# A change to a kernel

A Trainium2 kernel in raw Bass. Each change is traced through the code before it is run; then its result is given, and at the end why.

## The inputs

From the reference program:

~~~python
D_MODEL = 2048
BATCH = 1
SEQ = 256
DEPTH = 2
D_MIX = D_MODEL
HEAD_DIM = 128
N_HEADS_A = 8
N_HEADS_B = 8
D_A = N_HEADS_A * HEAD_DIM
D_B = N_HEADS_B * HEAD_DIM
IDX_HEADS = 16
IDX_DIM = 64
TOPK_MAX = 256
Q_BLOCK = 128
RET_CHUNK = 128
N_BUCKETS = 32
MAX_EXACT = 16
MAX_DISTANCE = 128
ROPE_BASE = 10000.0
EPS = 1e-6
IN_SIZES = (D_A, HEAD_DIM, HEAD_DIM, D_A, IDX_HEADS * IDX_DIM, IDX_DIM, IDX_HEADS, D_B, D_B, D_B, D_B)
N_IN = 2 * D_A + 2 * HEAD_DIM + IDX_HEADS * IDX_DIM + IDX_DIM + IDX_HEADS + 4 * D_B
DEPTH_2 = 1
PLE_DIM = 256
D_CONV = D_MODEL // 2
CONV_K = 3
D_REC = D_MODEL // 2
HG_HEAD_DIM = 128
HG_HEADS = D_REC // HG_HEAD_DIM
HG_VDIM = D_REC // HG_HEADS
CHUNK = 64
LB_FLOOR = 1e-30
IN_SPLITS = [D_CONV, D_CONV, D_CONV, D_CONV,
             D_REC, D_REC, D_REC, D_REC,
             D_MODEL, D_MODEL]
IN_COLS = sum(IN_SPLITS)
_drawn_inputs = setup_inputs
def setup_inputs(seed=0):
    out = dict(first_inputs(seed))
    for name, value in second_inputs(seed + 1).items():
        if name != "x":
            out[name + "_2"] = value
    return out
def setup_inputs(seed=0):
    import zlib
    import numpy as np
    out = dict(_drawn_inputs(seed))
    spreads = {}
    factors = {'q_norm_gain': 8.0,
     'k_norm_gain': 8.0,
     'ret_norm_gain': 4.968,
     'norm_mix_g_2': 4.236,
     'hg_norm_g_2': 64.0,
     'ple_norm_g_2': 64.0,
     'final_norm_g_2': 7.743,
     'p_2': 8.0,
     'w_ple_gate_2': 8.0,
     'w_ple_proj_2': 8.0}
    for name, (base, spread) in spreads.items():
        noise = np.random.default_rng([zlib.crc32(name.encode()), seed]).standard_normal(out[name].shape)
        drawn = base * np.exp(spread * noise) if base else spread * noise
        out[name] = __import__('jax').numpy.asarray(drawn.astype(out[name].dtype))
    for name, factor in factors.items():
        out[name] = (out[name] * factor).astype(out[name].dtype)
    return out
~~~

## The kernel

This version passes the check below. Parts that the changes do not touch are left out, as marked.

~~~python
from contextlib import ExitStack, contextmanager
import math
import numpy as np
import concourse.bass as bass
from concourse import mybir
F32 = mybir.dt.float32
F32R = mybir.dt.float32r
I32 = mybir.dt.int32
U8 = mybir.dt.uint8
ALU = mybir.AluOpType
ACT = mybir.ActivationFunctionType
AX = mybir.AxisListType.X
ds = bass.ds
P = 128
D = 2048
S = 256
M = S // P
KT = D // P
DEPTH = 2
HD = 128
NH = 8
# ... lines 22 to 24 left out
NB = 32
# ... lines 26 to 28 left out
CH = 512
# ... lines 30 to 40 left out
N_IN = GB + DA
NCH = N_IN // CH
# ... lines 43 to 45 left out
C_MASK = C_ID + P
C_INV = C_MASK + 2 * P
# ... lines 48 to 50 left out
C_EPS = C_B + NB
C_HPI = C_EPS + 1
C_PW = C_HPI + 1
C_N = C_PW + 2
V1 = {"b_mod": (0, 96), "norm_gain": (96, 32)}
V2, _at = {}, 0
for _n, _k in (("c", 16), ("norm_mix_g_2", 16), ("hg_norm_g_2", 8), ("ple_norm_g_2", 16), ("conv_w_2", 24),
               ("lb_param_2", 8), ("ret_norm_gain", 16), ("q_norm_gain", 2), ("k_norm_gain", 2)):
    V2[_n] = (_at, _k)
# ... lines 60 to 66 stand in the diff
def constants():
    k = np.zeros((P, C_N), np.float32)
    k[:, C_ID:C_ID + P] = np.eye(P)
    r = np.arange(P)
    k[:, C_MASK:C_MASK + P] = (r[None, :] >= r[:, None])
    k[:, C_MASK + P:C_MASK + 2 * P] = 1.0
    half = HD // 2
    k[:, C_INV:C_INV + half] = np.float32(10000.0) ** (-np.arange(half, dtype=np.float32) / np.float32(half))
    lg = np.log1p(-np.exp2(-5.0 - np.arange(NH)))
# ... lines 76 to 90 left out
class Seen:
    def __init__(self, eng, sem, start=0):
        self.eng, self.sem, self.n, self.i, self.per, self.base = eng, sem, start, None, 0, 0
    def next(self, more=1):
        self.n += more
        return self.n + self.base if self.i is None else self.i * self.per + (self.base + self.n)
    def skip(self, n):
        self.n += n
    def ahead(self, n):
        v = self.next(n)
        self.n -= n
        return v
# ... lines 103 to 113 left out
def build(nc, x, c, positions, rel_bias, norm_gain, w_mod, b_mod, w_in, q_norm_gain, k_norm_gain, ret_norm_gain,
# ... lines 115 to 117 left out
    with ctx:
        def sb(name, shape, dt=F32):
            return ctx.enter_context(nc.sbuf_tensor(name, shape, dt))
        def sem(name):
            return ctx.enter_context(nc.semaphore(name))
        xres = sb("xres", [P, M, D])
        ht_hi = sb("ht_hi", [P, KT, S], F32R)
        ht_lo = sb("ht_lo", [P, KT, S], F32R)
        proj = sb("proj", [P, M, 8192])
# ... lines 127 to 130 left out
        kst = sb("kst", [P, C_N])
        lvm = sb("lvm", [P, 5, P], U8)
        vcol = sb("vcol", [P, P + NV2])
        modc = sb("modc", [P, DEPTH * 48])
        acol = sb("acol", [P, DEPTH * KT])
        lbc = sb("lbc", [P, 3 * NH])
        cs = proj[:, 1, N_IN + 384:N_IN + 640].rearrange("p (a m d) -> p a m d", a=2, m=M)
# ... lines 138 to 140 left out
        st = sb("st", [P, 64])
# ... lines 142 to 146 left out
        eps = kst[:, C_EPS:C_EPS + 1]
# ... lines 148 to 158 left out
        pcol = proj[:, 1, 2562:2564]
        ang = proj[:, 1, 2564:2692].rearrange("p (m d) -> p m d", m=M)
        ang_n = proj[:, 1, 2692:2820].rearrange("p (m d) -> p m d", m=M)
        lb_t = proj[:, 1, 2820:2836].rearrange("p (a h) -> p a h", a=2)
        def one(ap, k):
            return ap[:, k:k + 1]
        def v1(n, i=0, k=1):
            return vcol[:, V1[n][0] + i:V1[n][0] + i + k]
        def v2(n, i=0, k=1):
            return vcol[:, P + V2[n][0] + i:P + V2[n][0] + i + k]
        bias = scr[:, 0:3072].rearrange("p (h k) -> p h k", h=NH)
# ... lines 170 to 200 left out
        def of_layer(l):
            return lambda k: (one(acol, l * KT + k), one(modc, l * 48 + k))
        def of_outputs(l):
            return lambda k: (None if k < NH else v2("ret_norm_gain", l * NH + k - NH), None)
        acc = ctx.enter_context(nc.psum_tensor("acc", [P, 2, M, CH], F32))
        tps = ctx.enter_context(nc.psum_tensor("tps", [P, 2, CH], F32))
# ... lines 207 to 209 left out
        s_x = sem("s_x")
# ... lines 211 to 220 left out
        acc_taken = sem("acc_taken")
        dve_link = sem("dve_link")
        dve_passed = sem("dve_passed")
        act_link = sem("act_link")
        pool_link = sem("pool_link")
        pool_passed = sem("pool_passed")
        mod_summed = sem("mod_summed")
        mod_taken = sem("mod_taken")
        gate_turned = sem("gate_turned")
        gate_rows = sem("gate_rows")
        gate_out = sem("gate_out")
        gate_bc = sem("gate_bc")
        onehot_ready = sem("onehot_ready")
        bias_product_ready = sem("bias_product_ready")
# ... lines 235 to 240 stand in the diff
        turned = sem("turned")
        turn_hi = sem("turn_hi")
        turn_lo = sem("turn_lo")
        proj_ready = sem("proj_ready")
        x_ready = sem("x_ready")
# ... lines 246 to 270 left out
        rot_done = sem("rot_done")
# ... lines 272 to 282 left out
        lb_exp = sem("lb_exp")
# ... lines 284 to 311 left out
        fin_ready = sem("fin_ready")
        s_out = sem("s_out")
        x_rows = x[0].rearrange("(m p) d -> p m d", p=P)
        out_rows = out[0].rearrange("(m p) d -> p m d", p=P)
# ... lines 316 to 327 left out
        REC, GATES, CONV = 4096, 8192, 0
# ... lines 329 to 331 left out
        def _(sp):
            free = Seen(sp, raw_read)
            sp.dma_start(vcol[0:96, 0:P], b_mod.rearrange("l (k p) -> (l k) p", p=P)).then_inc(s_vec, 16)
            sp.dma_start(vcol[96:128, 0:P], norm_gain.rearrange("l (k p) -> (l k) p", p=P)).then_inc(s_vec, 16)
            for name, ap in (("c", c), ("norm_mix_g_2", norm_mix_g_2), ("hg_norm_g_2", hg_norm_g_2),
# ... lines 337 to 340 left out
                sp.dma_start(xn[o:o + k, 0, 0, :], ap.rearrange("l (k p) -> (l k) p", p=P)).then_inc(s_vec, 16)
            o, k = V2["conv_w_2"]
            sp.dma_start(xn[o:o + k, 0, 0, :], conv_w_2[0].rearrange("t (k p) -> (t k) p", p=P)).then_inc(s_vec, 16)
            sp.dma_start(kst[:, :], consts).then_inc(s_const, 16)
            sp.dma_start(scr[:, 5376:6016], levels.rearrange("p n t -> p (n t)")).then_inc(s_const, 16)
            def pieces(src, col, n, width=CH, kts=4):
                for j in range(RAW):
                    sp.wait_ge(raw_read, free.next(2))
                    sp.dma_start(raw[:, j, 0:kts, 0:width], src(j, col, width)).then_inc(raw_landed[j], 16)
            def with_mod(src, col, mod, mod_col):
                for j in range(4):
                    for n, (w, at) in enumerate(((src, col), (mod, mod_col))):
                        slot = (2 * j + n) % RAW
                        sp.wait_ge(raw_read, free.next(2))
                        sp.dma_start(raw[:, slot, :, :], w(j, at, CH)).then_inc(raw_landed[slot], 16)
# ... lines 356 to 377 left out
            for col, n in W2_PARTS:
                with loop(sp, n, {free: 8}) as i:
                    pieces(full(wi2), col + i * CH, CH)
            with loop(sp, 4, {free: 8}) as i:
                pieces(two, i * CH, CH)
            with loop(sp, 4, {free: 8}) as i:
                pieces(full(wo2), i * CH, CH)
            with loop(sp, 4, {free: 8}) as i:
                pieces(full(wg2), i * CH, CH)
# ... lines 387 to 395 stand in the diff
            pe.sem_inc(turned, 2)
            pe.sem_inc(mod_summed, 2)
            pe.sem_inc(qn_turned, 2)
# ... lines 399 to 401 left out
            taken = Seen(pe, acc_taken)
            t_in, t_lo = Seen(pe, turn_in), Seen(pe, turn_lo)
            def gemm(turns, halves, group, width=CH, side=None, side_per=None, mods=0, drain=True,
                     turning=None):
# ... lines 406 to 412 left out
                def body(t, first):
                    for x, (slot, kts) in enumerate(halves):
                        buf = x // group % 2
                        if turning is not None and first and x < 8:
# ... lines 417 to 420 left out
                            if x == 7:
                                pe.wait_ge(turn_lo, t_lo.ahead(2))
                        if x % group == 0:
                            pe.wait_ge(acc_taken, taken.next())
# ... lines 425 to 441 left out
                if drain:
                    pe.wait_ge(acc_taken, taken.ahead(2))
# ... lines 444 to 469 left out
            m_taken = Seen(pe, mod_taken)
            def mod_sums(b):
                pe.wait_ge(mod_taken, m_taken.next())
# ... lines 473 to 500 left out
            def index_start(t, x, first):
                if x == 12:
                    pe.wait_ge(acc_taken, taken.ahead(1))
# ... lines 504 to 524 left out
            def heads(t, x, first):
                if first and x == 0:
                    pe.wait_ge(kt_ready, ktt.next())
                    pe.wait_ge(mod_taken, m_taken.ahead(1))
# ... lines 529 to 552 left out
            def retention(l, u):
                p, n = u // 6, u % 6
                for b in range(2):
                    h = 2 * p + b
                    if n == 0:
                        pe.wait_ge(rot_done, rd.next())
# ... lines 559 to 563 left out
                    if n == 2:
                        if p == 0:
                            pe.wait_ge(y_ready, yr.ahead(2))
# ... lines 567 to 571 left out
                    if n == 4:
                        pe.wait_ge(rst_ready, rs.next())
                        pe.wait_ge(acc_taken, 2 + (NCH + 1 + 4) * l + (12 if p < 2 else 13))
                        v = [proj[:, m, VB + h * HD:VB + (h + 1) * HD] for m in range(M)]
                        pe.matmul(sps[:, b, 0:P], rst[:, b, 0:P], v[0], start=True, stop=True)
                        pe.matmul(sps[:, b, P:S], rst[:, b, P:S], v[0], start=True, stop=False)
                        pe.matmul(sps[:, b, P:S], rst[:, b, S:S + P], v[1], start=False,
                                  stop=True).then_inc(ret_out, 1)
            for l in range(DEPTH):
                gemm(1, chunk_halves(2), 8, mods=2, turning=0)
                gemm(1, chunk_halves(2), 8, mods=2, side=index_start, drain=False)
                gemm(1, chunk_halves(2), 8, mods=2 * (l == 0), side=index, drain=False)
                gemm(1, chunk_halves(2), 8, mods=2 * (l == 0), side=sparse_keys, drain=False)
                gemm(2, chunk_halves(2), 8, side=heads, side_per={a: 4 for a in (qn, qtr, prb, ptr, yr)}, drain=False)
                gemm(1, chunk_halves(2), 8, side=lambda t, x, first: retention(l, x), drain=False)
                gemm(1, chunk_halves(1), 8, width=TAIL, side=lambda t, x, first: retention(l, 16 + x), drain=False)
                pe.wait_ge(mod_taken, m_taken.ahead(1))
                pe.wait_ge(acc_taken, taken.ahead(2))
                pe.transpose(tps[0:KT, 0, 0:P], modc[:, l * 48 + 32:l * 48 + 48], ident).then_inc(gate_turned, 1)
                pe.wait_ge(gate_rows, gt.next())
                pe.wait_ge(ret_taken, rt.ahead(2))
# ... lines 593 to 655 left out
            pe.wait_ge(cv_y, cy.ahead(2))
# ... lines 657 to 661 left out
            pe.wait_ge(turn_lo, t_lo.ahead(2))
            gemm(1, [(j, (0, 1)) for j in range(4)], 1)
        @block.scalar
        def _(act):
            act.sem_inc(acc_taken, 2)
# ... lines 667 to 672 left out
            act.dma_start(xres[:, :, :], x_rows).then_inc(s_x, 16)
# ... lines 674 to 677 left out
            def link(ins):
                ins.then_inc(act_link, 1)
                act.wait_ge(act_link, linked.next())
            linked = Seen(act, act_link)
            def split(turns, nh, group, width=CH, halves=2, evac=None, side=None, side_per=None, mods=0,
                      prior=None, flush=True, turning=None, scales=None):
                gb = nh // group
                def take(g, b):
                    act.wait_ge(split_used, results.next(group))
                    evac(g, b)
                def body(t, first):
                    for x in range(nh):
                        j = x // halves % RAW
                        if x // 8 < mods:
                            j = 2 * j % RAW
                            if x % halves == 0:
                                landed[j + 1].skip(16)
                        if x % halves == 0:
                            act.wait_ge(raw_landed[j], landed[j].next(16))
                        act.wait_ge(split_used, slot_free.next())
                        act.activation(w_hi[:, x % SPL, :, 0:width],
                                       raw[:, j, 2 * (x % halves):2 * (x % halves) + 2, 0:width],
                                       ACT.Copy).then_inc(hi_ready, 1)
                        if turning is not None and first and turning <= 2 * x < 16:
                            for k in (2 * x, 2 * x + 1):
                                turn_tile(k, *(scales(k) if scales else (None, None)))
                        if x % group == min(3, group - 1):
                            g = x // group - 1
                            if evac and not (first and x < group):
                                take(t * gb + g, g % 2)
                            if first and x < group and prior:
                                at, n = prior
                                act.wait_ge(split_used, results.next(8))
                                at(n, n % 2)
                        if side:
                            side(t, x, first)
                body(0, True)
                if turns > 1:
                    per = {slot_free: nh, results: nh if evac else 0, **(side_per or {})}
                    per.update({s: 16 * nh // (RAW * halves) + 16 * mods for s in landed})
                    with loop(act, turns - 1, per) as i:
                        body(i + 1, False)
                if not evac:
                    results.skip(turns * nh)
                elif flush:
                    take(turns * gb - 1, (turns * gb - 1) % 2)
            def turn_tile(k, scale, bias):
                act.wait_ge(turned, t_out.next())
                kw = {n: v for n, v in (("scale", scale), ("bias", bias)) if v is not None}
# ... lines 727 to 746 stand in the diff
                    act.wait_ge(onehot_ready, oh.next())
                if h % 4 == 0:
                    act.wait_ge(bias_added, added.next())
                r = act.activation(btmp[:, h // 4, h % 4, :], onehot[:, ds(bucket_at, 1), :].rearrange("p a k -> p (a k)"),
                                   ACT.Copy, scale=rbt[:, ds(bucket_at * NH + h, 1)])
                if h % 4 == 3:
                    r.then_inc(bias_product_ready, 1)
            act.wait_ge(s_rb, 16)
# ... lines 755 to 760 stand in the diff
            rr, ktn, qtn, dr = (Seen(act, s) for s in (sums_ready, k_turned, qi_turned, dots_ready))
            qnt, mx, pbt = Seen(act, qn_turned, 2), Seen(act, max_ready), Seen(act, probs_turned)
            rqt_t, rout, rvar = Seen(act, rqk_turned), Seen(act, ret_out), Seen(act, ret_var)
            gtu, grd, gout = Seen(act, gate_turned), Seen(act, gate_rows), Seen(act, gate_out)
            def bias_done():
                act.wait_ge(bias_added, 2 + 2 * NB)
            def to_proj(width=CH, func=ACT.Copy, base=0, step=CH, wait=None):
                def evac(g, b):
                    if wait:
                        wait()
                    act.activation(proj[:, :, ds(base + g * step, width)], acc[:, b, :, 0:width], func)\
# ... lines 772 to 782 stand in the diff
                        if x >= 8:
                            bias_beside(B_FIRST, B_A, x - 8, 24)
                def index_keys(t, x, first):
                    if l == 0:
                        bias_beside(B_FIRST, B_A, 8 + x, 24)
# ... lines 788 to 804 left out
                def norms(t, x, first):
# ... lines 806 to 809 left out
                    if x == 4 or x == 13:
                        a, z = (4, 9) if x == 4 else (0, 4)
                        act.wait_ge(sums_ready, rr.next())
                        act.activation(st[:, 24:42].rearrange("p (m h) -> p m h", m=M)[:, :, a:z],
                                       st[:, 4:22].rearrange("p (m h) -> p m h", m=M)[:, :, a:z],
                                       ACT.Sqrt, bias=eps, scale=1.0 / HD).then_inc(root_ready, 1)
                    if x == 8:
                        act.wait_ge(acc_taken, first_acc + 5)
                        act.activation(proj[:, :, GA:GA + DA], proj[:, :, GA:GA + DA], ACT.Silu).then_inc(ga_ready, 1)
                    if x == 14:
                        act.wait_ge(k_turned, ktn.next())
                        act.activation(ktile, tps[:, 0, S:2 * S], ACT.Copy, scale=v2("k_norm_gain", l)).then_inc(kt_ready, 1)
# ... lines 822 to 825 left out
                def heads(t, x, first):
# ... lines 827 to 834 left out
                    if n == 7:
                        for b in range(2):
                            act.wait_ge(max_ready, mx.next())
                            act.activation(lg[:, b, 0:P], lg[:, b, 0:P], ACT.Exp, bias=st[:, 44 + 2 * b:45 + 2 * b],
                                           accum_out=st[:, 48 + 2 * b:49 + 2 * b])
                            act.activation(lg[:, b, P:384], lg[:, b, P:384], ACT.Exp, bias=st[:, 45 + 2 * b:46 + 2 * b],
                                           accum_out=st[:, 49 + 2 * b:50 + 2 * b]).then_inc(probs_ready, 1)
                def retention(u):
# ... lines 843 to 847 left out
                    if u % 6 == 2 and u >= 8:
                        for b in range(2):
                            act.wait_ge(ret_out, rout.next())
                            for m in range(M):
                                q = C_QG + m * NH + 2 * (u // 6 - 1) + b
                                r = act.activation(ro[:, b, m, :], sps[:, b, m * P:(m + 1) * P], ACT.Copy,
                                                   scale=kst[:, q:q + 1])
                            r.then_inc(ret_taken, 1)
                    if u % 6 == 3 and u >= 9:
                        act.wait_ge(ret_var, rvar.next())
                        act.activation(st[:, 0:4], mv[:, :, 1], ACT.Sqrt, bias=eps).then_inc(ret_root, 1)
                down6, down4, down2 = (to_proj(base=a * CH, step=-CH) for a in (6, 4, 2))
                ends = to_proj(base=0, step=7 * CH)
                up8, up12 = to_proj(base=8 * CH, wait=bias_done if l == 0 else None), to_proj(base=12 * CH)
                split(1, 16, 8, evac=down6, mods=2, side=bias_a1, flush=False, turning=0, scales=of_layer(l))
                split(1, 16, 8, evac=down4, mods=2, side=index_keys, prior=(down6, 1), flush=False)
                split(1, 16, 8, evac=down2, mods=2 * (l == 0), side=index, prior=(down4, 1), flush=False)
                split(1, 16, 8, evac=ends, mods=2 * (l == 0), side=norms, prior=(down2, 1), flush=False)
                split(2, 16, 8, evac=up8, side=heads, side_per={qnt: 4, mx: 4, pbt: 4}, prior=(ends, 1), flush=False)
                probs_columns()
                split(1, 16, 8, evac=up12, side=lambda t, x, first: retention(x), prior=(up8, 3), flush=False)
                split(1, 8, 8, width=TAIL, evac=to_proj(TAIL, base=NCH * CH), side=lambda t, x, first: retention(16 + x),
# ... lines 870 to 873 left out
                act.activation(ttmp[0:KT, 0:P], tps[0:KT, 0, 0:P], ACT.Copy).then_inc(gate_rows, 1)
                act.wait_ge(gate_rows, grd.next())
                act.dma_start(gates[l * KT:(l + 1) * KT, :], ttmp[0:KT, 0:P]).then_inc(gate_out, 16)
                act.wait_ge(acc_taken, first_acc + NCH + 1)
                act.activation(proj[:, :, GB:GB + DA], proj[:, :, GB:GB + DA], ACT.Silu).then_inc(ga_ready, 1)
                def gate_rows_in(t, x, first):
                    if first and x == 4:
                        act.wait_ge(gate_out, gout.next(16))
# ... lines 882 to 889 stand in the diff
                act.wait_ge(hg_a, hga.next())
                act.activation(hax, tps[:, 0, 0:P], ACT.Copy).then_inc(hg_axr, 1)
            def hgrn_squares():
                act.wait_ge(hg_o, hgo.next())
                for m in range(M):
                    act.activation(hy[:, m, :], tps[:, 1, S + m * P:S + (m + 1) * P], ACT.Square,
                                   scale=HD ** -0.5, accum_out=st[:, m:m + 1]).then_inc(hg_ss, 1)
# ... lines 897 to 915 left out
            ngroups = 2 + DEPTH * (NCH + 1 + 4)
            for col, n in W2_PARTS:
                if col == CONV:
                    def evac(g, b):
                        act.activation(cg2[:, :, ds(g * CH, CH)], acc[:, b, :, :], ACT.Copy).then_inc(acc_taken, 1)
                else:
                    evac = to_proj(func=ACT.Sigmoid if col == GATES else ACT.Copy, base=4096 if col == GATES else 0)
# ... lines 923 to 926 left out
                else:
                    split(n // 2, 16, 8, evac=evac, turning=0 if col == REC else None,
                          scales=lambda k: (v2("norm_mix_g_2", k), None))
                ngroups += n
                if col == REC:
                    act.wait_ge(acc_taken, ngroups)
                    act.activation(proj[:, :, 0:1024], proj[:, :, 0:1024], ACT.Silu).then_inc(ga_ready, 1)
                    act.activation(proj[:, :, 3072:4096], proj[:, :, 3072:4096], ACT.Silu).then_inc(ga_ready, 1)
            act.wait_ge(acc_taken, ngroups)
# ... lines 936 to 946 left out
            split(4, 8, 4, turning=NH, scales=lambda k: (v2("hg_norm_g_2", k - NH), None))
            def last_inputs(t, x, first):
                if first and x == 8:
                    act.dma_start(proj[:, :, 6144:6400], p_2[0, 0].rearrange("(m p) d -> p m d", p=P))\
# ... lines 951 to 967 stand in the diff
            dve.sem_inc(mod_taken, 1)
            dve.sem_inc(turn_lo, 2)
            dve.sem_inc(dots_used, 2)
# ... lines 971 to 976 left out
            linked = Seen(dve, dve_link)
            def link(ins):
                ins.then_inc(dve_link, 1)
                dve.wait_ge(dve_link, linked.next())
# ... lines 981 to 983 left out
            def split(turns, nh, group, width=CH, halves=2, evac=None, side=None, side_per=None, mods=0,
# ... lines 985 to 989 left out
                def body(t, first):
                    for x in range(nh):
# ... lines 992 to 995 left out
                        dve.tensor_tensor(w_lo[:, x % SPL, :, 0:width],
                                          raw[:, j, 2 * (x % halves):2 * (x % halves) + 2, 0:width],
                                          w_hi[:, x % SPL, :, 0:width].bitcast(F32), ALU.subtract).then_inc(raw_read, 1)
# ... lines 999 to 1034 left out
            def turn_tile(k, scale, bias):
# ... lines 1036 to 1043 left out
                else:
                    r = dve.tensor_tensor(o, tps[:, b, 0:S], h, ALU.subtract)
                if bias is None:
                    t_lo.skip(1)
                r.then_inc(turn_lo, 1)
            dve.wait_ge(s_pos, 48)
            dve.wait_ge(s_const, 32)
            dve.tensor_copy(lvm[:, :, :], scr[:, 5376:6016].rearrange("p (n t) -> p n t", t=P))
# ... lines 1052 to 1072 stand in the diff
            link(dve.tensor_scalar(bucket, rel, 0.0, float(EXACT), ALU.max, ALU.min))
            for j in range(1, NB - EXACT):
                thr = math.ceil(EXACT * (MAXD / EXACT) ** (j / (NB - EXACT)))
                link(dve.scalar_tensor_tensor(bucket, rel, float(thr), bucket, ALU.is_ge, ALU.add))
# ... lines 1077 to 1089 stand in the diff
            mod_at = [8]
            def mod_piece(b, q, slot):
                if q == 0:
                    dve.wait_ge(mod_summed, m_free.next())
                dve.wait_ge(raw_landed[slot], m_land[slot].next(16))
                for u in range(2):
                    if q or u:
                        dve.wait_ge(raw_read, own.ahead(0))
                    for e in range(2):
# ... lines 1099 to 1101 left out
                        else:
                            r = dve.scalar_tensor_tensor(macc[:, b, e, :], raw[:, slot, 2 * u + e, :], v2("c", kt),
                                                         macc[:, b, e, :], ALU.mult, ALU.add)
                    r.then_inc(raw_read, 1)
                    own.skip(1)
            def mod_take(cm):
                dve.wait_ge(mod_summed, m_sum.next())
# ... lines 1109 to 1143 stand in the diff
                        dve.wait_ge(dots_used, du.next())
                        for m in range(M):
                            o = slice(0, P) if m == 0 else slice(P, 384)
                            w = WI + 2 * k + e
                            r = dve.scalar_tensor_tensor(idx[:, o], sps[:, e, o], proj[:, m, w:w + 1], idx[:, o],
                                                         ALU.mult, ALU.add)
                        r.then_inc(dots_used, 1)
                def index(t, x, first):
                    if x == 4:
                        dve.wait_ge(acc_taken, accs.next(3))
# ... lines 1154 to 1165 left out
                def scales(a, z):
                    dve.wait_ge(root_ready, root.next())
                    dve.reciprocal(st[:, 4:22].rearrange("p (m h) -> p m h", m=M)[:, :, a:z],
                                   st[:, 24:42].rearrange("p (m h) -> p m h", m=M)[:, :, a:z]).then_inc(rstd_ready, 1)
                tiles = [idx[:, 0:P], idx[:, P:384]]
                def norms_and_selection(t, x, first):
                    if x == 0 or x == 2:
                        index_sum(6 + x // 2)
                    if x == 2:
                        dve.wait_ge(dots_used, du.ahead(1))
                        dve.sem_inc(idx_ready, 1)
                    if x == 4:
                        dve.wait_ge(acc_taken, accs.next(3))
# ... lines 1179 to 1191 left out
                    if x == 13:
                        dve.wait_ge(acc_taken, accs.next())
# ... lines 1194 to 1219 left out
                def retention(u):
# ... lines 1221 to 1238 left out
                    if u % 6 == 4 and u >= 10:
                        dve.wait_ge(ret_root, rrt.next())
                        link(dve.reciprocal(st[:, 4:8], st[:, 0:4]))
                        for n in range(4):
                            col = VB + (2 * (u // 6 - 1) + n // 2) * HD
# ... lines 1244 to 1251 stand in the diff
                split(1, 16, 8, mods=mods, side=norms_and_selection, prior_mod=l == 0, keep_mod=l == 0)
                dve.wait_ge(ga_ready, gar.next())
                split(2, 16, 8, side=heads, side_per={sc: 4, lbr: 4, prb: 4, ho: 4, linked: 8}, prior_mod=l == 0)
                outputs(GA + 2 * HD)
                split(1, 16, 8, side=lambda t, x, first: retention(x))
                split(1, 8, 8, width=TAIL, side=lambda t, x, first: retention(16 + x))
# ... lines 1258 to 1261 left out
                def gated(g, b):
                    dve.wait_ge(gate_bc, 16 * (l + 1))
                    dve.wait_ge(x_ready, xfree.next())
                    dve.tensor_tensor(proj[:, 1, b * 1024:(b + 1) * 1024].rearrange("p (m n) -> p m n", m=M),
                                      acc[:, b, :, :],
                                      proj[:, 0, ds(g * CH, CH)].unsqueeze(1).broadcast_to([P, M, CH]),
                                      ALU.mult).then_inc(acc_taken, 1)
# ... lines 1269 to 1322 left out
            for col, n in W2_PARTS:
# ... lines 1324 to 1331 left out
                else:
                    split(n // 2, 16, 8, turning=0 if col == REC else None,
                          scales=lambda k: (v2("norm_mix_g_2", k), None))
# ... lines 1335 to 1337 left out
            with loop(dve, 4, {cuu: 2, chh: 2, cll: 2, linked: 6}) as i:
# ... lines 1339 to 1348 left out
                for b in range(2):
                    dve.wait_ge(cv_hi, chh.next())
                    at = ds(2 * i + b, 1)
                    dve.tensor_tensor(ht_lo[:, at, :].rearrange("p a t -> p (a t)"), ct[:, b, :],
                                      ht_hi[:, at, :].rearrange("p a t -> p (a t)").bitcast(F32),
                                      ALU.subtract).then_inc(cv_lo, 1)
            def merge(g, b):
                gt = proj[:, :, ds(4096 + b * 2048 + (g - b) * (CH // 2), CH)]
                dve.tensor_tensor(gt, acc[:, b, :, :], gt, ALU.mult).then_inc(acc_taken, 1)
            split(4, 8, 4, evac=merge, turning=NH, scales=lambda k: (v2("hg_norm_g_2", k - NH), None))
            def add_x(g, b):
                xs = xres[:, :, ds(g * CH, CH)]
                dve.tensor_tensor(xs, acc[:, b, :, :], xs, ALU.add).then_inc(acc_taken, 1)
            split(2, 16, 8, evac=add_x, turning=0)
            row_scale()
            accs.skip(8 + 4)
# ... lines 1365 to 1376 stand in the diff
                                         ALU.mult, ALU.mult).then_inc(fin_ready, 1)
        @block.gpsimd
        def _(pool):
            pool.sem_inc(x_ready, 2)
            pool.sem_inc(bias_added, 2)
            linked = Seen(pool, pool_link)
            def link(ins):
                ins.then_inc(pool_link, 1)
                pool.wait_ge(pool_link, linked.next())
            prod, badd = Seen(pool, bias_product_ready), Seen(pool, bias_added)
            def bias_sum(n):
                with loop(pool, n, {prod: 2, badd: 2}):
                    for b in range(2):
# ... lines 1390 to 1392 left out
                        pool.tensor_tensor(o, o, btmp[:, b, :, :], ALU.add).then_inc(bias_added, 1)
# ... lines 1394 to 1396 left out
            rstd, accs = Seen(pool, rstd_ready), Seen(pool, acc_taken, 2)
# ... lines 1398 to 1416 left out
            xs = Seen(pool, acc_taken, 2)
            for l in range(DEPTH):
                pool.wait_ge(rstd_ready, rstd.next())
# ... lines 1420 to 1422 left out
                pool.wait_ge(acc_taken, accs.next(3))
                pool.wait_ge(turned, xfree.ahead(2))
# ... lines 1425 to 1431 left out
                pool.wait_ge(acc_taken, accs.next(3))
                pool.wait_ge(rstd_ready, rstd.next())
# ... lines 1434 to 1440 left out
                pool.wait_ge(acc_taken, accs.next())
                pool.wait_ge(rstd_ready, rstd.next())
                pool.wait_ge(mb_ready, mbr.next(2))
                pool.wait_ge(k_turned, ktn.next(2))
                if l == 0:
                    pool.wait_ge(mod_taken, 1 + 16)
                with loop(pool, 2, {qnf: 4, lbf: 4}) as i:
                    for n in range(4):
                        h, b = i * -4 + (4 + n), n % 2
                        pool.wait_ge(qn_turned, qnf.next())
                        pool.tensor_tensor(xn[:, b, :, :], proj[:, :, ds(i * (-4 * HD) + (QA + (4 + n) * HD), HD)],
                                           rs9[:, :, ds(h, 1)].broadcast_to([P, M, HD]), ALU.mult).then_inc(qn_ready, 1)
                        pool.wait_ge(logits_ready, lbf.next())
                        pool.tensor_tensor(lb_s[:, b, :], bias[:, ds(h, 1), :].rearrange("p a k -> p (a k)"), mb,
                                           ALU.add).then_inc(lb_ready, 1)
                pool.wait_ge(qn_turned, qnf.ahead(2))
                pool.wait_ge(acc_taken, accs.next(4))
# ... lines 1458 to 1461 left out
                with loop(pool, 4, {linked: 2, rdone: 2}) as i:
                    for b in range(2):
# ... lines 1464 to 1471 left out
                        pool.tensor_tensor(x2, t4[2], t4[3], ALU.add).then_inc(rot_done, 1)
                        pool.wait_ge(rot_done, rdone.next())
# ... lines 1474 to 1477 left out
                pool.wait_ge(acc_taken, accs.next(4))
                turn(NH // 2, lambda o, k: pool.tensor_tensor(o, proj[:, :, ds(VB + k * P, P)], proj[:, :, ds(GB + k * P, P)],
                                                              ALU.mult))
                for g in range(4):
                    pool.wait_ge(acc_taken, accs.next())
# ... lines 1483 to 1550 left out
~~~

## The check

Each version is built for the chip and then run in the instruction-level simulator with its race detector on. The run must end, and the outputs must be finite and agree with the reference within bounds. A version can fail by a data race, a semaphore race, a deadlock, NaN or inf, wrong values, a read of memory that it has not written, or a refusal by the build. The simulator fills memory that was never written with NaN and refuses most reads of bytes that still belong to an earlier tile.

## Change 1, to the kernel above

~~~diff
--- before.py
+++ after.py
@@ -60,7 +60,7 @@
     _at += _k
 NV2 = _at
 LEVELS = 7
-B_FIRST, B_A, B_B = 14, 9, 6
+B_FIRST, B_A, B_B = 13, 10, 6
 B_C = NB - B_FIRST - B_A - B_B
 RAW = 4
 SPL = 4
@@ -235,6 +235,8 @@
         bias_added = sem("bias_added")
         rot_ready = sem("rot_ready")
         sums_ready = sem("sums_ready")
+        squares_ready = sem("squares_ready")
+        row_summed = sem("row_summed")
         root_ready = sem("root_ready")
         rstd_ready = sem("rstd_ready")
         turn_in = sem("turn_in")
@@ -387,9 +389,10 @@
             for j in range(RAW):
                 sp.wait_ge(raw_read, free.next(2))
                 sp.dma_start(raw[:, j, 0:2, :], wp2[:, :, j * CH:(j + 1) * CH]).then_inc(raw_landed[j], 16)
-            sp.wait_ge(fin_ready, 2)
-            sp.dma_start(out_rows, proj[:, :, 0:D]).then_inc(s_out, 16)
-            sp.wait_ge(s_out, 16)
+            for m in range(M):
+                sp.wait_ge(fin_ready, m + 1)
+                sp.dma_start(out_rows[:, m, :], proj[:, m, 0:D]).then_inc(s_out, 16)
+            sp.wait_ge(s_out, 16 * M)
         @block.tensor
         def _(pe):
             pe.sem_inc(split_used, SPL)
@@ -727,20 +730,23 @@
                 act.activation(ht_hi[:, k, :], tps[:, k % 2, 0:S], ACT.Copy if bias is None else ACT.Identity,
                                **kw).then_inc(turn_hi, 1)
             xr = Seen(act, x_ready, 2)
-            def row_sums(n_x):
+            rsum = Seen(act, row_summed)
+            def row_squares(g, at):
                 for m in range(M):
-                    act.activation(proj[:, m, 0:D], xres[:, m, :], ACT.Square, accum_out=st[:, m:m + 1])\
-                       .then_inc(act_link, 1)
-                act.wait_ge(act_link, linked.next(2))
+                    act.activation(proj[:, m, at + g * CH:at + (g + 1) * CH], xres[:, m, g * CH:(g + 1) * CH], ACT.Square,
+                                   accum_out=st[:, 56 + 4 * m + g:57 + 4 * m + g]).then_inc(squares_ready, 1)
+            def row_root():
+                act.wait_ge(row_summed, rsum.next())
                 act.activation(st[:, 2:4], st[:, 0:2], ACT.Sqrt, bias=eps, scale=1.0 / D).then_inc(root_ready, 1)
             act.wait_ge(vec_turned, 1)
             link(act.activation(vcol[:, :], tps[:, 0, 0:P + NV2], ACT.Copy))
             act.activation(v2("c", 0, KT), v2("c", 0, KT), ACT.Silu).then_inc(vec_ready, 1)
-            act.wait_ge(rot_ready, 1)
-            act.activation(cs[:, 1, :, :], ang, ACT.Sin).then_inc(rot_done, 1)
-            act.activation(cs[:, 0, :, :], ang_n, ACT.Sin, bias=kst[:, C_HPI:C_HPI + 1]).then_inc(rot_done, 1)
             act.wait_ge(lb_stats, 1)
             act.activation(lb_t[:, 1, :], lb_t[:, 0, :], ACT.Exp).then_inc(lb_exp, 1)
+            act.wait_ge(s_x, 16)
+            for g in range(4):
+                row_squares(g, 0)
+            row_root()
             oh, added = Seen(act, onehot_ready), Seen(act, bias_added)
             def bias_product(bucket_at, h):
                 if h == 0:
@@ -755,6 +761,9 @@
             with loop(act, B_FIRST, {oh: 1, added: 2}) as i:
                 for h in range(NH):
                     bias_product(i, h)
+            act.wait_ge(rot_ready, 1)
+            act.activation(cs[:, 1, :, :], ang, ACT.Sin).then_inc(rot_done, 1)
+            act.activation(cs[:, 0, :, :], ang_n, ACT.Sin, bias=kst[:, C_HPI:C_HPI + 1]).then_inc(rot_done, 1)
             def bias_beside(first, n, x, steps):
                 for k in range(x * n * NH // steps, (x + 1) * n * NH // steps):
                     bias_product(first + k // NH, k % NH)
@@ -772,11 +781,11 @@
                        .then_inc(acc_taken, 1)
                 return evac
             for l in range(DEPTH):
-                if l == 0:
-                    act.wait_ge(s_x, 16)
-                else:
-                    act.wait_ge(x_ready, xr.next(4))
-                row_sums(l)
+                if l:
+                    for g in range(4):
+                        act.wait_ge(x_ready, xr.next())
+                        row_squares(g, D)
+                    row_root()
                 first_acc = 2 + (NCH + 1 + 4) * l
                 def bias_a1(t, x, first):
                     if l == 0:
@@ -882,8 +891,10 @@
                         act.dma_start(proj[:, 0, 0:D], gates[l * KT:(l + 1) * KT, :].rearrange("k p -> (k p)")
                                       .partition_broadcast(P)).then_inc(gate_bc, 16)
                 split(2, 16, 8, mods=2 * (l == 0), side=gate_rows_in, turning=0, scales=of_outputs(l))
-            act.wait_ge(x_ready, xr.next(4))
-            row_sums(2)
+            for g in range(4):
+                act.wait_ge(x_ready, xr.next())
+                row_squares(g, D)
+            row_root()
             hgt, hgf, hgd1, hgd2, hga, hgo = (Seen(act, s) for s in (hg_turned, hg_f, hg_d1, hg_d2, hg_a, hg_o))
             hgt.skip(1)
             def hgrn_cross():
@@ -951,17 +962,18 @@
                        .then_inc(p_landed, 16)
                     act.dma_start(proj[:, 0, 4096:6144], final_norm_g_2.partition_broadcast(P)).then_inc(fin_g, 16)
             split(2, 16, 8, side=last_inputs, turning=0)
-            act.wait_ge(acc_taken, ngroups + 8 + 4)
-            row_sums(3)
+            for g in range(4):
+                act.wait_ge(acc_taken, ngroups + 8 + g + 1)
+                row_squares(g, D)
+            row_root()
             split(2, 16, 8, evac=to_proj(func=ACT.Sigmoid), turning=0, scales=lambda k: (v2("ple_norm_g_2", k), None))
             for k in range(2):
                 turn_tile(k, None, None)
-            split(1, 4, 1, halves=1, evac=to_proj(base=2048))
-            act.wait_ge(x_ready, 2 + 8 + 1)
-            for m in range(M):
-                act.activation(proj[:, m, 0:D], xres[:, m, :], ACT.Square, accum_out=st[:, m:m + 1]).then_inc(act_link, 1)
-            act.wait_ge(act_link, linked.next(2))
-            act.activation(st[:, 2:4], st[:, 0:2], ACT.Sqrt, bias=eps, scale=1.0 / D).then_inc(root_ready, 1)
+            split(1, 4, 1, halves=1)
+            for g in range(4):
+                act.wait_ge(x_ready, 2 + 8 + g + 1)
+                row_squares(g, D)
+            row_root()
         @block.vector
         def _(dve):
             dve.sem_inc(raw_read, 8)
@@ -1052,21 +1064,6 @@
             dve.tensor_copy(prow, prow_i)
             link(dve.tensor_copy(pcol, pcol_i))
             for m in range(M):
-                r = dve.tensor_scalar(ang[:, m, :], kst[:, C_INV:C_INV + HD // 2], pcol[:, m:m + 1], None, ALU.mult)
-            link(r)
-            big = 1.5 * 2 ** 23
-            link(dve.tensor_scalar(ang_n, ang, 1.0 / (2 * math.pi), big, ALU.mult, ALU.add))
-            link(dve.tensor_scalar(ang_n, ang_n, -big, None, ALU.add))
-            c1 = 6.28125
-            c2 = float(np.float32(2 * math.pi - c1).view(np.uint32) & np.uint32(0xfffff000))
-            c2 = float(np.uint32(np.float32(2 * math.pi - c1).view(np.uint32) & np.uint32(0xfffff000)).view(np.float32))
-            c3 = 2 * math.pi - c1 - c2
-            for cc in (c1, c2, c3):
-                link(dve.scalar_tensor_tensor(ang, ang_n, -cc, ang, ALU.mult, ALU.add))
-            link(dve.tensor_scalar(ang, ang, 3.1415925, -3.1415925, ALU.min, ALU.max))
-            link(dve.tensor_scalar(ang_n, ang, -1.0, None, ALU.mult))
-            dve.tensor_tensor(ang_n, ang, ang_n, ALU.min).then_inc(rot_ready, 1)
-            for m in range(M):
                 o = slice(0, P) if m == 0 else slice(P, 384)
                 r = dve.tensor_scalar(rel[:, o], prow[:, 0:(m + 1) * P], pcol[:, m:m + 1], -1.0, ALU.subtract, ALU.mult)
             link(r)
@@ -1077,13 +1074,6 @@
             dve.wait_ge(vec_ready, 1)
             lp = v2("lb_param_2", 0, NH)
             dve.tensor_tensor(lb_t[:, 0, :], lp, lp, ALU.subtract).then_inc(lb_stats, 1)
-            dve.wait_ge(lb_exp, 1)
-            link(dve.reciprocal(lb_t[:, 0, :], lb_t[:, 1, :]))
-            link(dve.tensor_tensor(lb_t[:, 0, :], lb_t[:, 0, :], lb_t[:, 1, :], ALU.mult))
-            link(dve.tensor_tensor(lb_t[:, 1, :], lb_t[:, 0, :], lb_t[:, 0, :], ALU.subtract))
-            link(dve.tensor_scalar(lb_t[:, 1, :], lb_t[:, 1, :], 0.0, 1.0 - 1e-6, ALU.max, ALU.min))
-            dve.tensor_scalar(lbc[:, 0:NH], lb_t[:, 1, :], -1.0, 1.0, ALU.mult, ALU.add)
-            link(dve.tensor_scalar(lbc[:, NH:2 * NH], lb_t[:, 1, :], 1e-30, None, ALU.max))
             m_free, m_sum = Seen(dve, mod_summed), Seen(dve, mod_summed, 2)
             m_land = [Seen(dve, s) for s in raw_landed]
             own = Seen(dve, raw_read, 8)
@@ -1109,35 +1099,69 @@
                 dve.tensor_tensor(modc[:, ds(cm * 4, 4)], tps[:, 1, 0:4], vcol[:, ds(V1["b_mod"][0] + cm * 4, 4)],
                                   ALU.add).then_inc(mod_taken, 1)
             def onehots(first):
-                for k in range(4):
+                for k in range(2):
                     dve.tensor_tensor(onehot[:, ds(first + k, 1), :].rearrange("p a k -> p (a k)"), bucket,
                                       kst[:, ds(C_B + first + k, 1)].broadcast_to([P, 384]), ALU.is_equal)\
                        .then_inc(onehot_ready, 1)
+            root, accs = Seen(dve, root_ready), Seen(dve, acc_taken, 2)
+            sqr = Seen(dve, squares_ready)
+            def row_scale():
+                dve.wait_ge(squares_ready, sqr.next(8))
+                dve.tensor_reduce(st[:, 0:2], st[:, 56:64].rearrange("p (m g) -> p m g", m=M), AX, ALU.add)\
+                   .then_inc(row_summed, 1)
+                dve.wait_ge(root_ready, root.next())
+                dve.reciprocal(st[:, 22:24], st[:, 2:4]).then_inc(rstd_ready, 1)
+            def angles():
+                for m in range(M):
+                    r = dve.tensor_scalar(ang[:, m, :], kst[:, C_INV:C_INV + HD // 2], pcol[:, m:m + 1], None, ALU.mult)
+                link(r)
+                big = 1.5 * 2 ** 23
+                link(dve.tensor_scalar(ang_n, ang, 1.0 / (2 * math.pi), big, ALU.mult, ALU.add))
+                link(dve.tensor_scalar(ang_n, ang_n, -big, None, ALU.add))
+                c1 = 6.28125
+                c2 = float(np.float32(2 * math.pi - c1).view(np.uint32) & np.uint32(0xfffff000))
+                c2 = float(np.uint32(np.float32(2 * math.pi - c1).view(np.uint32) & np.uint32(0xfffff000)).view(np.float32))
+                c3 = 2 * math.pi - c1 - c2
+                for cc in (c1, c2, c3):
+                    link(dve.scalar_tensor_tensor(ang, ang_n, -cc, ang, ALU.mult, ALU.add))
+                link(dve.tensor_scalar(ang, ang, 3.1415925, -3.1415925, ALU.min, ALU.max))
+                link(dve.tensor_scalar(ang_n, ang, -1.0, None, ALU.mult))
+                dve.tensor_tensor(ang_n, ang, ang_n, ALU.min).then_inc(rot_ready, 1)
+            def lower_bound():
+                dve.wait_ge(lb_exp, 1)
+                link(dve.reciprocal(lb_t[:, 0, :], lb_t[:, 1, :]))
+                link(dve.tensor_tensor(lb_t[:, 0, :], lb_t[:, 0, :], lb_t[:, 1, :], ALU.mult))
+                link(dve.tensor_tensor(lb_t[:, 1, :], lb_t[:, 0, :], lb_t[:, 0, :], ALU.subtract))
+                link(dve.tensor_scalar(lb_t[:, 1, :], lb_t[:, 1, :], 0.0, 1.0 - 1e-6, ALU.max, ALU.min))
+                dve.tensor_scalar(lbc[:, 0:NH], lb_t[:, 1, :], -1.0, 1.0, ALU.mult, ALU.add)
+                link(dve.tensor_scalar(lbc[:, NH:2 * NH], lb_t[:, 1, :], 1e-30, None, ALU.max))
             def mod_turn(i, first):
                 for b in range(2):
                     for q in range(4):
                         mod_piece(b, q, q)
                         if q == 1 and not (first and b == 0):
                             mod_take(2 * i + b - 1)
-                    onehots(i * 8 + 4 * b)
+                    onehots(i * 4 + 2 * b)
+                    if first and b == 0:
+                        lower_bound()
+                    if first and b == 1:
+                        angles()
+                        row_scale()
             mod_turn(0, True)
             with loop(dve, 3, {m_free: 2, m_sum: 2, own: 16, **{s: 32 for s in m_land}}) as i:
                 mod_turn(i + 1, False)
             mod_take(7)
-            root, accs = Seen(dve, root_ready), Seen(dve, acc_taken, 2)
             rl, sc, lbr, prb, ho = (Seen(dve, s) for s in (relu_ready, scores_ready, lb_ready, probs_ready, heads_out))
             du, rsr, rtk, rrt = Seen(dve, dots_used, 1), Seen(dve, rs_ready), Seen(dve, ret_taken, 2), Seen(dve, ret_root)
             gar, xfree, mbr = Seen(dve, ga_ready), Seen(dve, x_ready), Seen(dve, idx_causal)
             mbd = Seen(dve, mb_ready)
-            def row_scale():
-                dve.wait_ge(root_ready, root.next())
-                dve.reciprocal(st[:, 22:24], st[:, 2:4]).then_inc(rstd_ready, 1)
             mtk = Seen(dve, mod_taken, 1)
             for l in range(DEPTH):
                 dve.wait_ge(mod_taken, mtk.next(8 if l == 0 else 12))
                 link(dve.scalar_tensor_tensor(acol[:, l * KT:(l + 1) * KT], modc[:, l * 48 + KT:l * 48 + 2 * KT], 1.0,
                                               v1("norm_gain", l * KT, KT), ALU.add, ALU.mult))
-                row_scale()
+                if l:
+                    row_scale()
                 def index_sum(k):
                     for e in range(2):
                         dve.wait_ge(relu_ready, rl.next())
@@ -1244,8 +1268,11 @@
                             r = dve.tensor_scalar(proj[:, n % 2, col:col + HD], ro[:, n // 2, n % 2, :], mv[:, n, 0:1],
                                                   st[:, 4 + n:5 + n], ALU.subtract, ALU.mult)
                         r.then_inc(yb_ready, 2)
+                def last_onehots(t, x, first):
+                    if l == 0 and x >= 8:
+                        onehots(NB // 2 + 2 * (x - 8))
                 mods = 2 * (l == 0)
-                split(1, 16, 8, mods=2, keep_mod=True, turning=0, scales=of_layer(l))
+                split(1, 16, 8, mods=2, keep_mod=True, side=last_onehots, turning=0, scales=of_layer(l))
                 split(1, 16, 8, mods=2, prior_mod=True, keep_mod=True)
                 link(dve.memset(idx, 0.0))
                 split(1, 16, 8, mods=mods, side=index, prior_mod=True, keep_mod=l == 0)
@@ -1365,12 +1392,17 @@
             split(2, 16, 8, turning=0, scales=lambda k: (v2("ple_norm_g_2", k), None))
             for k in range(2):
                 turn_tile(k, None, None)
-            split(1, 4, 1, halves=1)
-            dve.wait_ge(acc_taken, accs.next(8))
-            link(dve.tensor_tensor(proj[:, :, 0:D], proj[:, :, 0:D], proj[:, :, D:2 * D], ALU.mult))
-            dve.tensor_tensor(xres[:, :, :], xres[:, :, :], proj[:, :, 0:D], ALU.add).then_inc(x_ready, 1)
-            dve.wait_ge(root_ready, root.next())
-            link(dve.reciprocal(st[:, 22:24], st[:, 2:4]))
+            dve.wait_ge(acc_taken, accs.next(4))
+            def embedding(g, b):
+                e = proj[:, :, g * CH:(g + 1) * CH]
+                ins = dve.tensor_tensor(e, acc[:, b, :, :], e, ALU.mult)
+                ins.then_inc(acc_taken, 1)
+                dve.wait_ge(acc_taken, accs.next())
+                xs = xres[:, :, g * CH:(g + 1) * CH]
+                dve.tensor_tensor(xs, xs, e, ALU.add).then_inc(x_ready, 1)
+            split(1, 4, 1, halves=1, evac=embedding)
+            row_scale()
+            dve.wait_ge(rstd_ready, 4 + 2 * DEPTH)
             dve.wait_ge(fin_g, 16)
             for m in range(M):
                 dve.scalar_tensor_tensor(proj[:, m, 0:D], xres[:, m, :], st[:, 22 + m:23 + m], proj[:, 0, 4096:6144],
~~~

### Trace

1. The hunks, in order.
- B_FIRST/B_A go 14/9 to 13/10. The sum is 23 both times, so B_C stays 32-13-10-6 = 3.
- New semaphores `squares_ready`, `row_summed`.
- SP stores the output in two DMAs, one per m, `s_out` to 32.
- ACT: `row_sums` becomes `row_squares(g, at)` (proj columns at+g·512, st 56..63) plus `row_root`. The first squares come before the bias loop, the Sin calls after it.
- ACT: layer starts, the post-layer place, the place after wo2 and the final one use squares by group. The last projection is no longer evacuated by ACT.
- DVE: angles and lower bound move into `mod_turn(0, True)`. Onehots are made 2 at a time, the last 16 in layer 0's first split.
- DVE: `row_scale` gains a reduce, and runs early for l = 0.
- DVE: `embedding` evacuates the last four groups (acc, proj 0:2048, xres, x_ready), then `row_scale()` and a wait on `rstd_ready`.

2. Does start-up deadlock? ACT runs `lb_exp` as soon as `lb_stats` is 1, then squares, then waits for `row_summed` 1. DVE in `mod_turn(0, True)` makes onehots 0,1, waits `lb_exp` 1 (available), makes onehots 2,3, runs `angles()` and then `row_scale()`, which waits for `squares_ready` 8. ACT gives 4·2 = 8 with only `s_x` between `lb_exp` and the squares. ACT's root follows the reduce, and DVE's reciprocal follows the root. None of these waits needs the bias loop, so the cycle is absent.

3. Onehot supply. `mod_turn` i = 0..3 makes i·4+2b+{0,1}, thus 0..15. The ACT loop uses 0..12. Sin then waits `rot_ready`, given in the first turn. `last_onehots` at x = 8..15 makes 16..31. `bias_beside(13, 10, x-8, 24)` at x = 15 covers k = 23..25, reaching bucket 13+24//8 = 16, made by DVE at x = 8. That closes without a cycle.
`bucket` must now stay intact until x = 15 of that split, while ACT at x = 11 evacuates group 0 to proj 3072:3584. The line placing `bucket` is left out, so this is not decidable.

4. First squares write proj[:, m, 0:2048]. The visible temporaries `pcol`, `ang`, `ang_n`, `lb_t` occupy 2562:2836 of m = 1, clear of that range. `cs` starts at N_IN+384, also clear. Before the change the same 0:2048 was written while onehots 14..31 could still be read from `bucket` and `onehot`; the wait on that side is unchanged in kind.

5. Later squares use 2048:4096. `gated` holds gates in proj[:, 0, 0:2048] and products in proj[:, 1, 0:2048], so group g's squares do not hit group g+1's products. VB/GB reads by Pool feed the turned tiles, and x_ready of the first output group comes after PE has used those tiles. `merge` touches 4096 upwards. `xr` gives 3,4,5,6 for l = 1 and 7,8,9,10 after the layers, matching 2 + 4 per layer.

6. Are st 56..63 overwritten too early? ACT waits `row_summed` in each `row_root` before the next set, and that increment is on DVE's completed reduce. The `st[:, 0:2]` write is read by ACT only after the same wait. Closed by `act.wait_ge(row_summed, rsum.next())`.

7. Final projection. ACT's `split(1, 4, 1, halves=1)` has no evac, so it skips 4 results. DVE waits for `accs.next(4)`, the four sigmoid groups, then per group increments `acc_taken` and waits for its own increment. At x = 1 it takes g = 0 by the pattern printed on ACT (DVE's copy is partly left out), and PE needs that only for group 2. Operands are acc (the sole PSUM input) and SBUF `e`, legal on VectorE. x_ready goes 11..14, and ACT waits for 2+8+g+1 = 11..14. Squares at 2048:4096 no longer meet an ACT evacuation there. This closes.

8. Output. `fin_ready` gets one increment per m, in DVE order. SP waits 1, then 2, and stores disjoint halves; m = 0's row is complete at 1. `s_out` reaches 32 = 16·M. Closes.

9. The reciprocal before the output. Removed: `link(dve.reciprocal(st[:, 22:24], st[:, 2:4]))`, where link waited for completion. Added: `row_scale()`, whose last instruction is `dve.reciprocal(st[:, 22:24], st[:, 2:4]).then_inc(rstd_ready, 1)`, then `dve.wait_ge(rstd_ready, 4 + 2 * DEPTH)`, a wait for 8. Is the final increment the eighth?
Per layer Pool does `rstd.next()` three times: one after the row scale and two for `scales`, matching ACT's root increments at x == 4 and x == 13. Two layers give 6.
After the layers ACT calls `row_root()`, which waits for a `row_summed` that only `row_scale` supplies; that call, on left-out lines, gives 7. The visible `row_scale()` after `add_x` gives 8. The final one gives 9.

10. Cross-check by row scales alone: l = 0 (now in `mod_turn`), l = 1, post-layer, after add_x, final = 5. `scales` gives 2·DEPTH = 4. The sum is 9, and 4 + 2·DEPTH = 8 counts only four row scales. The value 8 stands before the final reciprocal is even issued, so the wait passes at once.

11. Does anything else order the read? `fin_g` is a DMA of the gain, unrelated. The next instruction reads xres, `st[:, 22 + m:23 + m]` as a per-partition scalar, and proj. The Trainium skill's VectorE page says the DRAIN does not make a same-engine read-after-write safe and that a `[P,1]` statistic used as the next op's scalar is read stale without a semaphore. The reciprocal's only increment is `rstd_ready` to 9, which nobody awaits before this read. The earlier `root_ready` wait covers only st 2:4.

12. The last xres adds are covered: ACT waits x_ready 14 before group 3's squares, DVE then waits `squares_ready`, so the adds are complete. Only st 22:24 is unordered.

13. Ranking. The unordered write and read of st 22:24 at the end exists on every schedule, since 8 is always reached earlier. The place of `bucket` is only an open point. The kernel should reach its end without a hang, and the race detector should report a same-engine read-after-write on st 22:24. Stale scales, hence wrong values, would be the same fault's second form.

Verdict before the run: it fails with a data race (chance of passing: 5 in 100).

### Result

The version failed with a data race.

~~~text
PsumBankConflict: PSUM bank conflict (core 0): PE WRITE(tps) and the earlier DVE READ(tps) both use PSUM bank 5, partitions 0-31, and nothing orders them: the earlier instruction is DVE instruction #192 and engine PE is only synchronized with DVE instructions through #189.
Prior Instruction I-12134 : DVE TensorTensor wait:S[mod_summed]>=10 out=[dt.float32@modc_set+28:[[96, 128], [1, 4]]] in=[dt.float32@tps_set+512:[[1024, 128], [1, 4]], dt.float32@vcol_set+28:[[236, 128], [1, 4]]] op=AluOpType.add  update:S[mod_taken]++1
Current Instruction I-1029 :  PE Matmult wait:S[turn_lo]>=2 out=[dt.float32@tps_set+512:[[1024, 128], [1, 128]]] in=[dt.float32@kst_set:[[516, 128], [1, 128]], dt.float32@xn_set+256:[[512, 128], [1, 128]]] start_tensor_calc=True stop_tensor_calc=True is_transpose=True tile_size=(128, 128) tile_position=(0, 0) 
~~~

## Trying a fix

PE transposes tile `xn_set+256` into `tps` bank 5 while `mod_take(7)` (DVE #192, from `mod_summed` >= 10 to `mod_taken`) may still read that bank; PE knows DVE only through #189. PE's printed wait is `turn_lo` >= 2, which the initial `dve.sem_inc(turn_lo, 2)` meets. Before the change, `rstd_ready` came after `mod_take(7)` and the `acol` write, so Pool's first tile carried that order. `row_scale()` in `mod_turn(0, True)` now releases Pool earlier. ACT's `of_layer` scales from `acol` lose their order too, so a PE wait for `mod_take(7)` alone would fall short. The repair must delay only the increment: keep the reduce early, and put the reciprocal after `acol`. Separately, the end wait of 8 found in steps 9 to 11 is mended with `link`.

~~~diff
--- before.py
+++ after.py
@@ -1106,10 +1106,14 @@
             root, accs = Seen(dve, root_ready), Seen(dve, acc_taken, 2)
             sqr = Seen(dve, squares_ready)
-            def row_scale():
+            def row_sums():
                 dve.wait_ge(squares_ready, sqr.next(8))
                 dve.tensor_reduce(st[:, 0:2], st[:, 56:64].rearrange("p (m g) -> p m g", m=M), AX, ALU.add)\
                    .then_inc(row_summed, 1)
+            def row_recip():
                 dve.wait_ge(root_ready, root.next())
-                dve.reciprocal(st[:, 22:24], st[:, 2:4]).then_inc(rstd_ready, 1)
+                return dve.reciprocal(st[:, 22:24], st[:, 2:4])
+            def row_scale():
+                row_sums()
+                row_recip().then_inc(rstd_ready, 1)
             def angles():
                 for m in range(M):
@@ -1147,5 +1151,5 @@
                     if first and b == 1:
                         angles()
-                        row_scale()
+                        row_sums()
             mod_turn(0, True)
             with loop(dve, 3, {m_free: 2, m_sum: 2, own: 16, **{s: 32 for s in m_land}}) as i:
@@ -1162,5 +1166,6 @@
                                               v1("norm_gain", l * KT, KT), ALU.add, ALU.mult))
                 if l:
-                    row_scale()
+                    row_sums()
+                row_recip().then_inc(rstd_ready, 1)
                 def index_sum(k):
                     for e in range(2):
@@ -1402,6 +1407,6 @@
                 dve.tensor_tensor(xs, xs, e, ALU.add).then_inc(x_ready, 1)
             split(1, 4, 1, halves=1, evac=embedding)
-            row_scale()
-            dve.wait_ge(rstd_ready, 4 + 2 * DEPTH)
+            row_sums()
+            link(row_recip())
             dve.wait_ge(fin_g, 16)
             for m in range(M):
~~~

The first `rstd_ready` again follows DVE's waits for `mod_take(7)` and `acol`, so Pool, PE and ACT inherit both. ACT still gets `row_summed` before its bias loop, so start-up does not block. `root` is still counted once per row scale. The final reciprocal no longer raises `rstd_ready`, and no printed line needs that increment. The main remaining risk is the left-out place of `bucket`, which now has to last into layer 0's first split. Chance of passing: 77 in 100.

The patched version passed the check.

The pass shows the repaired orders hold together; no hunk was run alone, and the patched version was not run on a chip. It cures the fault but gives up the early reciprocal: Pool's first tiles wait for `acol` without reading it. "The repair must delay only the increment" is too strong: `pe.wait_ge(mod_taken, m_taken.ahead(1))` before the first `gemm`, plus an ACT wait for an increment on the `acol` write, would order both reads by the printed lines and keep Pool's early release. The path from Pool through PE to ACT, and what Pool's first tiles read, rest partly on left-out lines.

## Why change 1 failed

The deciding rule is the message's own: two engines use one PSUM bank on the same partitions, and nothing orders them. Before the change, Pool's wait for `rstd_ready` at the head of each layer protected the read, since layer 0's increment stood behind `dve.wait_ge(mod_taken, mtk.next(8 if l == 0 else 12))`.

For `st[:, 22:24]` the rule is that a wait orders a read behind a producer only if its count cannot be reached before the producer has completed.

The Trainium skill's PSUM page says that the hardware does not arbitrate. On overlap it raises `PSUM_COLLISION` and colliding reads mostly return wrong data. A run on a chip could go wrong in this way, and also by the transpose overwriting the sums before they are read.

The trace in hindsight. The forecast of a data race was right by another cause: steps 9 to 11 named `st[:, 22:24]`, and the run stopped at `tps`. Their count agrees with the printed waits, 3·2 + 3 = 9 against a wait for 8, though the calls of `scales` and one of `row_scale` stand on left-out lines. By that count the failing version has that fault too, and the patched version orders the read through `link`; its effect alone is not run.

Step 12, "Only st 22:24 is unordered", is false for the kernel as a whole: bank 5 and `acol` are too.

Step 13 is false in "should reach its end" and in the race it expected to be reported.

Step 4, "the wait on that side is unchanged in kind", is false: 14 `onehot_ready` waits once preceded the squares, now `lb_stats` 1 and `s_x` 16.

Step 2 tested the moved `row_scale()` for deadlock alone. Step 3's `bucket` doubt rested on left-out lines; the pass raises no objection.

To carry over. When the producer of a semaphore is moved earlier, list every buffer and PSUM bank that its waiters, and the engines that wait on those in turn, were ordered against through the old position. Check each for another order, besides checking for cycles.
